# A change to a kernel

A Trainium2 kernel in raw Bass. Each change is traced through the code before it is run; then its result is given, and at the end why.

## The inputs

From the reference program:

~~~python
D_MODEL = 1024
BATCH = 1
SEQ = 128
DEPTH = 1
DEC_BATCH = 1
DEC_SEQ = 2048
PAST_LEN = 128
GRID_W = 64
D_MIX = D_MODEL
D_ATT = D_MIX // 2
D_CONV = D_MIX - D_ATT
HEAD_DIM = 64
V_DIM = 2 * HEAD_DIM
N_ATT_HEADS = D_ATT // V_DIM
CONV_W = 3
ROPE_FREQS = HEAD_DIM // 4
ROPE_BASE = 10000.0
Q_BLOCK = 128
EPS = 1e-6
SPLITS = (D_ATT, D_ATT, D_ATT, D_ATT, D_CONV, D_CONV, D_CONV, D_CONV)
D_IN = sum(SPLITS)
kernel_name = "hymba_diffattn_shortconv_dit_step"
_drawn_inputs = setup_inputs
def setup_inputs(seed: int = 0) -> dict:
    key = jax.random.key(seed)
    ks = jax.random.split(key, 20)
    f = jnp.float32
    nrm = lambda k, s, sc: jax.random.normal(k, s, f) * sc
    return {
        "x_prompt": nrm(ks[0], (BATCH, SEQ, D_MODEL), 1.0),
        "x_sample": nrm(ks[1], (DEC_BATCH, DEC_SEQ, D_MODEL), 1.0),
        "cache_k": nrm(ks[2], (DEC_BATCH, DEPTH, PAST_LEN, N_ATT_HEADS, 2, HEAD_DIM), 1.0),
        "cache_v": nrm(ks[3], (DEC_BATCH, DEPTH, PAST_LEN, N_ATT_HEADS, V_DIM), 1.0),
        "c": nrm(ks[4], (DEC_BATCH, D_MODEL), 1.0),
        "c_ctx": nrm(ks[5], (D_MODEL,), 1.0),
        "norm_w": 1.0 + nrm(ks[6], (DEPTH, D_MODEL), 0.02),
        "w_ada": nrm(ks[7], (DEPTH, D_MODEL, 3 * D_MODEL), 0.5 * D_MODEL ** -0.5),
        "b_ada": nrm(ks[8], (DEPTH, 3 * D_MODEL), 0.02),
        "w_in": nrm(ks[9], (DEPTH, D_MODEL, D_IN), D_MODEL ** -0.5),
        "q_norm_w": 1.0 + nrm(ks[10], (DEPTH, HEAD_DIM), 0.02),
        "k_norm_w": 1.0 + nrm(ks[11], (DEPTH, HEAD_DIM), 0.02),
        "lambda_q1": nrm(ks[12], (DEPTH, HEAD_DIM), 0.1),
        "lambda_k1": nrm(ks[13], (DEPTH, HEAD_DIM), 0.1),
        "lambda_q2": nrm(ks[14], (DEPTH, HEAD_DIM), 0.1),
        "lambda_k2": nrm(ks[15], (DEPTH, HEAD_DIM), 0.1),
        "subln_w": 1.0 + nrm(ks[16], (DEPTH, V_DIM), 0.02),
        "conv_w": nrm(ks[17], (DEPTH, CONV_W, D_CONV), CONV_W ** -0.5),
        "conv_b": nrm(ks[18], (DEPTH, D_CONV), 0.02),
        "w_out": nrm(ks[19], (DEPTH, D_MIX, D_MODEL), D_MIX ** -0.5),
    }
def setup_inputs(seed=0):
    import zlib
    import numpy as np
    out = dict(_drawn_inputs(seed))
    spreads = {}
    factors = {'cache_k': 8.0,
     'cache_v': 8.0,
     'norm_w': 2.843,
     'q_norm_w': 8.0,
     'k_norm_w': 2.739,
     'lambda_q1': 8.0,
     'lambda_k1': 4.597,
     'lambda_q2': 64.0,
     'lambda_k2': 8.0,
     'subln_w': 64.0,
     'conv_b': 26.682}
    for name, (base, spread) in spreads.items():
        noise = np.random.default_rng([zlib.crc32(name.encode()), seed]).standard_normal(out[name].shape)
        drawn = base * np.exp(spread * noise) if base else spread * noise
        out[name] = __import__('jax').numpy.asarray(drawn.astype(out[name].dtype))
    for name, factor in factors.items():
        out[name] = (out[name] * factor).astype(out[name].dtype)
    return out
~~~

## The kernel

This version passes the check below. Parts that the changes do not touch are left out, as marked.

~~~python
import math
from contextlib import ExitStack
import numpy as np
import concourse.bass as bass
from concourse import mybir
F32 = mybir.dt.float32
F32R = mybir.dt.float32r
ALU = mybir.AluOpType
ACT = mybir.ActivationFunctionType
AX = mybir.AxisListType
P = 128
D = 1024
DJ = D // P
SAMPLE, PROMPT, CACHE = 2048, 128, 128
T = SAMPLE + PROMPT
KEYS = SAMPLE + CACHE
KCOLS = KEYS + PROMPT
H = 4
HD = 64
N = 512
NG = -(-T // N)
GW = -(-T // (NG * 64)) * 64
GROUPS = [(g * GW, min(GW, T - g * GW)) for g in range(NG)]
# ... lines 24 to 27 left out
XN = len(XGROUPS)
KT = KEYS // P
# ... lines 30 to 33 left out
QK_UNITS = 2 * NG
CV = 5
CV_UNITS = CV * NG
QT = SAMPLE // P
NORM_AT = {2: 0, 4: 1, 5: 2, 6: 3}
ITS = H * QT // 4
TGROUPS = [(0, 4), (4, 4), (8, 4), (12, 4), (16, 1)]
PIECES = [(0, 1024), (1024, SAMPLE), (SAMPLE, KEYS)]
# ... lines 42 to 48 stand in the diff
    if isinstance(value, int) and value <= 0:
        return
    eng.wait_ge(sem, value)
def hymba_layer(nc, a):
# ... lines 53 to 57 left out
    with ctx:
        def sb(name, shape, dt=F32, c=ctx):
            return c.enter_context(nc.sbuf_tensor(name, shape, dt))
        def sem(name):
            return ctx.enter_context(nc.semaphore(name))
        ps = ctx.enter_context(nc.psum_tensor("ps", [P, 8, N], F32))
        cst = sb("cst", [P, 3, P])
        ident, ones, blk = cst[:, 0], cst[:, 1], cst[:, 2]
# ... lines 66 to 71 left out
        xss = sb("xss", [P, XN, 2])
# ... lines 73 to 85 left out
        cb = sb("cb", [P, D])
        cw = sb("cw", [P, 4])
        with ExitStack() as actx:
# ... lines 89 to 92 left out
                craw = sb("craw", [P, H * P], F32, mctx)
            hT = sb("hT", [P, 2, DJ, T], F32R, actx)
# ... lines 95 to 100 stand in the diff
        with ExitStack() as bctx:
            kb = sb("kb", [P, 2, 2, KEYS], F32R, bctx)
            qb = sb("qb", [P, 4, 2, 2, P], F32R, bctx)
            e1 = sb("e1", [P, 2, KEYS], F32, bctx)
            e0 = sb("e0", [P, 4, KEYS], F32, bctx)
# ... lines 106 to 123 left out
        with ExitStack() as cctx:
            atr = sb("atr", [P, H, N], F32, cctx)
            csr = sb("csr", [P, 4, N], F32, cctx)
            sb("pad0", [P, 2 * KEYS - 8 * N], F32, cctx)
            mixc0 = sb("mixc0", [P, 2, H, N], F32R, cctx)
# ... lines 129 to 135 stand in the diff
            sb("pad4", [P, 2 * KEYS - 8 * N], F32, cctx)
            xr0 = sb("xr0", [P, DJ, N], F32, cctx)
            sb("pad5", [P, 2 * KEYS - 8 * N], F32, cctx)
# ... lines 139 to 147 stand in the diff
        vhi, vlo = scr[:, 6656:7168], scr[:, 7168:7680]
        vout = [vhi, vlo]
        cosT, sinT = scr[:, 0:T], scr[:, T:2 * T]
        qsq, qhi, qlo = ([scr[:, 2 * T + (2 * i + b) * N:2 * T + (2 * i + b + 1) * N] for b in range(2)] for i in range(3))
        qrs, qzn, qt1, qt2 = ([qx[:, 2 * i + b] for b in range(2)] for i in range(4))
        sig = scr[:, 0:2 * N].rearrange("p (b n) -> p b n", b=2)
        gs, ccs, cc_, chi, clo = (scr[:, i * N:(i + 1) * N] for i in range(2, 7))
        ub = scr[:, 7 * N:7 * N + SAMPLE + 2]
        up = scr[:, 7 * N + SAMPLE + 2:7 * N + SAMPLE + 2 + PROMPT + 2]
        g0 = 7 * N + SAMPLE + PROMPT + 4
        gcb = scr[:, g0:g0 + T]
        def useq(tg):
            c0, n = GROUPS[tg]
            return [(ub, c0, slice(0, n))] if tg < TG else [(ub, c0, slice(0, SPLIT)), (up, 0, slice(SPLIT, n))]
        def behind(tg):
            return (GROUPS[tg][0] - 1 if tg else 0), (T if tg == TG else GROUPS[tg][0] + GROUPS[tg][1] - 1)
# ... lines 164 to 170 left out
        s_gate = [sem(f"s_gate{i}") for i in range(2)]
        sc_zero = sem("sc_zero")
# ... lines 173 to 179 stand in the diff
        mod_tr = sem("mod_tr")
        s_raw2 = [sem(f"s_raw2{i}") for i in range(2)]
# ... lines 182 to 192 left out
        sq_ready = sem("sq_ready")
# ... lines 194 to 201 left out
        w_lo = sem("w_lo")
        z_mm = sem("z_mm")
        z_used = sem("z_used")
# ... lines 205 to 208 left out
        sh_ready = sem("sh_ready")
        p_t1 = sem("p_t1")
# ... lines 211 to 251 left out
        c_at = sem("c_at")
        c_ga = sem("c_ga")
# ... lines 254 to 259 stand in the diff
        c_y1 = sem("c_y1")
        c_y2 = sem("c_y2")
# ... lines 262 to 267 left out
        V_UNITS = TILES
        QK0 = V_UNITS
        CV0 = V_UNITS + H * QK_UNITS
# ... lines 271 to 277 stand in the diff
        def r32(ap):
            return ap.bitcast(F32R)
        def v_tiles(g):
            return range(max(0, 2 * g - 3), 2 * g - 1) if g < XN else range(2 * g - 3, TILES)
        def trbank(g):
            cnt = TGROUPS[g][1]
            return ps[:, 5 + g % 2, 0:cnt * P] if g < 4 else ps[:, 4, 2 * P:(2 + cnt) * P]
        @block.sync
        def _(sp):
            def load_w(c, buf):
                sp.dma_start(raw[:, buf], a["w_in"][c]).then_inc(s_raw[buf], 16)
# ... lines 289 to 291 left out
            def load_ada(hf):
                sp.dma_start(wad[:, hf], a["w_ada"][4 * hf:4 * hf + 4].rearrange("n p j c -> p n j c"))\
# ... lines 294 to 300 stand in the diff
            load_xt(0)
            load_ada(0)
# ... lines 303 to 306 left out
            load_w(0, 0)
            load_w(1, 1)
# ... lines 309 to 317 stand in the diff
                sp.dma_start(spill["k"][:, hl, :, T:KCOLS].rearrange("h p t -> p h t"),
                             src.rearrange("p (h t) -> p h t", h=H)).then_inc(stored, 16)
# ... lines 320 to 337 stand in the diff
                    sp.wait_ge(hlo_ready, XN)
                    sp.dma_start(scr[:, 0:2 * T], a["rope"]).then_inc(s_rope, 16)
                for t in v_tiles(g):
                    sp.wait_ge(z_used, t + 1)
# ... lines 342 to 344 left out
            for h in range(H):
                for u in range(QK_UNITS):
                    c0, n = GROUPS[u % NG]
# ... lines 348 to 356 stand in the diff
                    sp.wait_ge(q_lo, QK_UNITS * h + u + 1)
                    dst = spill["k"] if u < NG else spill["q"]
                    for hl, src in ((0, qhi), (1, qlo)):
                        sp.dma_start(dst[h, hl, :, c0:c0 + n], src[u % 2][:, 0:n]).then_inc(q_stored[u % 2], 16)
# ... lines 361 to 367 left out
            def load_k(head):
                for hl in range(2):
                    for k0, k1, c0 in ((0, SAMPLE, 0), (SAMPLE, KEYS, T)):
# ... lines 371 to 389 left out
            def load_prompt_v():
# ... lines 391 to 404 stand in the diff
                for hl, src in ((0, chi), (1, clo)):
                    sp.dma_start(spill["cv"][f, hl, :, c0:c1], src[:, 0:c1 - c0]).then_inc(stored, 16)
# ... lines 407 to 410 left out
            for f in range(H):
                c = CVC + CV * f
# ... lines 413 to 431 stand in the diff
                        load_w(c + 6, 1)
                    if tg == TG and f + 1 < H:
                        sp.wait_ge(w_lo, c + 6)
                        load_w(c + 7, 0)
                    if not (f == H - 1 and tg == TG):
                        store_conv(f, tg)
                    if f == H - 1 and tg < TG:
                        if tg == 0:
                            sp.wait_ge(stored, 32 + 32 * NG * f)
                            for i in range(2):
                                sp.wait_ge(v_stored[i], 16 * ((TILES + 1 - i) // 2))
                                sp.wait_ge(q_stored[i], 32 * H * QK_UNITS // 2)
                        sp.wait_ge(z_mm, CV0 + CV_UNITS * f + CV * (tg + 1))
# ... lines 445 to 451 stand in the diff
            first_keys(GROUPS[TG][0], SAMPLE, GROUPS[TG][0], s_k)
            first_keys(SAMPLE, KEYS, T, s_k)
# ... lines 454 to 460 left out
            def load_wo(n):
                wait(sp, c_wlo, n - 1)
                sp.dma_start(worw[:, n % 2], a["w_out"][n]).then_inc(c_raw[n % 2], 16)
            def load_att(tg):
                c0, n = GROUPS[tg]
                wait(sp, c_lo, 4 * tg)
# ... lines 467 to 470 left out
                sp.dma_start(atr[:, :, 0:n], spill["att"][:, :, c0:c0 + n].rearrange("h p t -> p h t")).then_inc(c_at, 16)
# ... lines 472 to 474 left out
            def load_mix(tg):
                c0, n = GROUPS[tg]
                par = tg % 2
                wait(sp, o_mm, DJ * (tg - 1))
# ... lines 479 to 481 left out
            def load_x(tg):
                c0, n = GROUPS[tg]
                par = tg % 2
                wait(sp, o_used, DJ * (tg - 1))
# ... lines 486 to 527 left out
        def _(pool):
            pool.memset(sc[:], 0.0).then_inc(sc_zero, 1)
            pool.memset(eps[:], EPS).then_inc(zr_ready, 1)
            pool.memset(lamc[:, 0:1], 1.0).then_inc(p_t1, 1)
            pool.wait_ge(s_rope, 16)
            def qk_unit(h, u, unit=True, lo=True):
                k = QK_UNITS * h + u
                b = u % 2
                if unit:
                    n = GROUPS[u % NG][1]
                    t1, t2 = qt1[b][:, 0:n], qt2[b][:, 0:n]
                    cols = slice(GROUPS[u % NG][0], GROUPS[u % NG][0] + n)
                    if u == NG + 1:
                        pool.wait_ge(aux_stored, 16 * (h + 2))
                    pool.wait_ge(z_used, QK0 + k + 1)
                    wait(pool, q_hi, k - 1)
                    wait(pool, q_lo, k - 1)
                    pool.tensor_tensor(t1, qzn[b][:, 0:n], cosT[:, cols], ALU.mult).then_inc(p_t1, 1)
                    pool.wait_ge(sh_ready, k + 1)
                    pool.tensor_tensor(t2, t2, sinT[:, cols], ALU.mult).then_inc(p_t2, 1)
                    pool.wait_ge(p_t1, 1 + k + 1)
                    pool.wait_ge(p_t2, k + 1)
                    pool.tensor_tensor(t1, t1, t2, ALU.add).then_inc(zr_ready, 1)
                if lo:
                    n = GROUPS[(u - 1) % NG][1]
                    pool.wait_ge(q_hi, k)
                    if u > 2 or not isinstance(h, int) or h > 0:
                        pool.wait_ge(q_stored[1 - b], 32 * (5 * h + (u - 3) // 2 + 1))
                    pool.tensor_tensor(r32(qlo[1 - b][:, 0:n]), qt1[1 - b][:, 0:n], qhi[1 - b][:, 0:n], ALU.subtract)\
                        .then_inc(q_lo, 1)
# ... lines 558 to 593 left out
        def _(pe):
            def spread(g):
                pe.wait_ge(dg_ready, g + 1)
                wait(pe, xn_ready, g - 1)
# ... lines 598 to 600 left out
            def passes(out, slot_of, rhs_of, parts=None, ready=0, factors=None):
                todo = [(0, 0), (0, 1), (1, 0)]
                for i, (l, r) in enumerate(todo):
                    if parts and i in (0, 2):
                        pe.wait_ge(parts[i // 2], ready)
                    if parts and ready == 1 and i < 2:
                        pe.wait_ge((w_hi, w_lo)[i], 4)
# ... lines 608 to 612 left out
                mm.then_inc(z_mm, 1)
# ... lines 614 to 626 left out
            for hf in range(4):
                pe.wait_ge(s_wada[hf], 16)
                columns(ps[:, hf, :], lambda j: wad[:, hf, :, j, :]).then_inc(mod_mm, 1)
# ... lines 630 to 634 left out
            for g in range(XN):
                for t in range(2 * g, min(2 * g + 2, TILES)):
                    wait(pe, z_used, t - 4)
# ... lines 638 to 644 left out
            def qk_sums(k, u):
                n = GROUPS[u % NG][1]
                pe.wait_ge(sq_ready, XN + k + 1)
                wait(pe, std_ready, XN + k - 1)
                pe.matmul(ps[:, 5 + (XN + u) % 2, 0:n], blk, qsq[u % 2][:, 0:n], start=True, stop=True)\
                    .then_inc(sum_mm, 1)
            def qk_unit(h, u, last=True):
                c0, n = GROUPS[u % NG]
                k = QK_UNITS * h + u
                if u % NG == 0:
                    pe.wait_ge(w_lo, QKC + 2 * h + u // NG + 1)
                pe.wait_ge(z_used, QK0 + k - 4)
                passes(ps[:, (QK0 + u) % BANKS, 0:n], lambda l, j: w[:, 4 if u < NG else 0, l, j, :],
                       lambda r, j: hT[:, r, j, c0:c0 + n])
                if last:
                    qk_sums(k - 1, (u - 1) % QK_UNITS)
# ... lines 661 to 666 left out
            with pe.Fori(0, H) as f:
                for tg in range(NG):
                    c0, n = GROUPS[tg]
                    for s in range(CV):
                        if tg == 0:
                            pe.wait_ge(w_lo, CVC + CV * f + s + 1)
                        pe.wait_ge(z_used, CV0 + CV_UNITS * f + CV * tg + s - 4)
# ... lines 674 to 694 left out
            def transposes(n, t, g):
# ... lines 696 to 702 left out
                if g == 1:
                    wait(pe, t_dve, n)
                else:
                    wait(pe, t_act, {0: 4 * n - 1, 2: 4 * n + 1, 3: 4 * n + 2, 4: 4 * n}[g])
# ... lines 707 to 725 left out
            def step(it, t, sc=True, tr=True, tr_last=True, pv=True):
                n = 4 * it + t
                for p in range(4):
                    if sc:
# ... lines 730 to 737 left out
                        wait(pe, exp_done, 4 * n + p - 1)
# ... lines 739 to 744 left out
                    if pv:
                        half = t % 2
                        b = t // 2
                        if p == 1 - half:
                            pe.wait_ge(s_v[half], (32 if half else 16) * ((it + 3) // 4))
                            if half == 0:
                                pe.wait_ge(t_act, 4 * (n - 3) + 3)
                                wait(pe, att_evac, 2 * it - (2 if t == 0 else 1))
# ... lines 753 to 758 left out
                    if sc and p == 1:
                        wait(pe, expc_done, n)
                        wait(pe, t_act, 4 * (n - S_TR))
                        scores(it, t, ps[:, 4, 0:P], 0, SAMPLE, KEYS)
                        scores(it, t, ps[:, 4, P:2 * P], 1, SAMPLE, KEYS).then_inc(s_ctx, 1)
            pe.wait_ge(z_used, ALL)
# ... lines 765 to 775 left out
                        prompt_product()
            with pe.Fori(2, ITS) as it:
# ... lines 778 to 784 stand in the diff
                else:
                    bank = 6 + k % 2
                    if k == H:
                        pe.wait_ge(t_dve, NT)
                    elif k == H + 1:
# ... lines 790 to 796 stand in the diff
                if half == 0:
                    if tg == 0:
# ... lines 799 to 832 left out
        def _(act):
# ... lines 834 to 838 left out
            def w_split(c, buf, slot, ordinal):
                act.wait_ge(s_raw[buf], 16 * ordinal)
                act.activation(w[:, slot, 0], raw[:, buf], ACT.Copy).then_inc(w_hi, 1)
            def v_hi(t):
                act.wait_ge(z_mm, t + 1)
                if t < 2:
                    act.wait_ge(stored, 32)
                else:
# ... lines 847 to 855 stand in the diff
                act.activation(modr[:, hf * N:(hf + 1) * N], ps[:, hf, :], ACT.Copy).then_inc(mod_cp, 1)
            def x_root(g):
                m = XGROUPS[g][1] // P
                act.wait_ge(sq_ready, g + 1)
                act.activation(xsd[:, g, 0:m], xss[:, g, 0:m], ACT.Sqrt, scale=1.0 / D, bias=eps[:]).then_inc(std_ready, 1)
# ... lines 861 to 873 left out
            for g in range(XN):
# ... lines 875 to 889 left out
                if 1 <= g < XN - 2:
                    x_square(g + 2)
# ... lines 892 to 898 stand in the diff
            for i in range(2):
                act.wait_ge(v_stored[i], 16 * ((TILES + 1 - i) // 2))
            act.wait_ge(aux_stored, 16)
            def qk_unit(h, u, sq=True, root=True, hi=True):
                k = QK_UNITS * h + u
                b = u % 2
                if sq:
                    n = GROUPS[u % NG][1]
                    act.wait_ge(z_mm, QK0 + k + 1)
                    act.wait_ge(sum_mm, XN + k - 1)
                    act.activation(qsq[b][:, 0:n], ps[:, (QK0 + u) % BANKS, 0:n], ACT.Square).then_inc(sq_ready, 1)
                if root:
                    n = GROUPS[(u - 1) % NG][1]
                    act.wait_ge(sum_mm, XN + k)
                    act.wait_ge(z_used, QK0 + k - 2)
                    act.activation(qrs[1 - b][:, 0:n], ps[:, 5 + (XN + u - 1) % 2, 0:n], ACT.Sqrt,
                                   scale=1.0 / HD, bias=eps[:]).then_inc(std_ready, 1)
                if u == 1 and sq:
                    act.wait_ge(z_mm, QK0 + QK_UNITS * h)
                    w_split(QKC + 2 * h + 1, 1, 0, 2 + h)
                if u == 6:
                    act.wait_ge(z_mm, QK0 + QK_UNITS * h + NG)
                    w_split(QKC + 2 * h + 2, 0, 4, 3 + h)
                if hi:
                    n = GROUPS[(u - 2) % NG][1]
                    act.wait_ge(zr_ready, 1 + k - 1)
                    if u > 3 or not isinstance(h, int) or h > 0:
                        act.wait_ge(q_stored[b], 32 * (5 * h + (u - 4) // 2 + 1))
# ... lines 927 to 941 stand in the diff
                    n = GROUPS[tg][1]
                    for s in range(2):
# ... lines 944 to 955 stand in the diff
                    w_split(0, 1, CV_SLOT[1], 8 + 2 * f)
# ... lines 957 to 961 left out
            def prompt_hi():
                act.wait_ge(pr_mm, 2)
                act.activation(atp[:].rearrange("p h t -> p (h t)"), ps[:, 7, :], ACT.Copy).then_inc(pr_a, 1)
            def prompt_out():
                act.wait_ge(pr_mm, 3)
                act.activation(pro[:], ps[:, 7, :], ACT.Copy).then_inc(pr_a, 1)
# ... lines 968 to 973 left out
            def tr_act(n, t, g):
                j0, cnt = TGROUPS[g]
                act.wait_ge(t_mm, 5 * n + g + 1)
                if g == 0 and t % 2 == 0:
                    wait(act, pv_mm, n - 2)
                act.activation(at[:, t // 2, j0:j0 + cnt, (t % 2) * P:(t % 2 + 1) * P],
                               trbank(g).rearrange("p (j q) -> p j q", j=cnt), ACT.Copy).then_inc(t_act, 1)
            def att_out(it, t):
                pb = 1 if t == 0 else 0
                act.wait_ge(pv_mm, 4 * it + t - S_PV)
                wait(act, att_stored[pb], 16 * (it - (2 if t == 0 else 1)))
                act.activation(atto[:, pb], ps[:, 7, pb * 2 * P:(pb + 1) * 2 * P], ACT.Copy).then_inc(att_evac, 1)
# ... lines 986 to 999 left out
            def step(it, t, sc=True, tr=True, tr_last=True, out=True, scale=True, after=False):
                n = 4 * it + t
                b = t % 2
                for p in range(4):
# ... lines 1004 to 1006 left out
                    if sc and p == 3:
                        act.wait_ge(mxc_done, n + 1)
                        wait(act, a1_ready, n - 1)
                        for mc in range(2):
                            dst = e0[:, t] if mc == 0 else e1[:, b]
                            em = act.activation(dst[:, SAMPLE:KEYS], ps[:, 4, mc * P:(mc + 1) * P], ACT.Exp,
                                                bias=stt[:, b, 0, 3 * mc + 2:3 * mc + 3],
                                                accum_out=stt[:, b, 1, 3 * mc + 2:3 * mc + 3])
                        em.then_inc(expc_done, 1)
                    if sc:
                        act.wait_ge(mx_done, 4 * n + p + 1)
                        if p == 0:
                            wait(act, t_mm, 5 * (n - 3))
                        if p == 2:
                            wait(act, a_ready, n - 1)
                        dst = e0[:, t] if m == 0 else e1[:, b]
                        act.activation(dst[:, c * 1024:(c + 1) * 1024],
                                       ps[:, 2 * c:2 * c + 2, :].rearrange("p c n -> p (c n)"), ACT.Exp,
                                       bias=stt[:, b, 0, 3 * m + c:3 * m + c + 1],
                                       accum_out=stt[:, b, 1, 3 * m + c:3 * m + c + 1]).then_inc(exp_done, 1)
# ... lines 1027 to 1032 left out
                    if tr and p < 3:
                        tr_act(n - S_TR, (t - S_TR) % 4, p)
# ... lines 1035 to 1040 stand in the diff
                        fm = act.activation(stt[:, b, 3, 3 * m:3 * m + 3], stt[:, b, 0, 3 * m:3 * m + 3], ACT.Exp,
                                            scale=-1.0, bias=stt[:, b, 5, 2 + m:3 + m])
                    fm.then_inc(f_done, 1)
            def square(tg, h):
                n = GROUPS[tg][1]
                k = H * tg + h
                if h == 0:
# ... lines 1048 to 1053 stand in the diff
                act.wait_ge(c_sum, k + 1)
                bank = k if tg == 0 else 6 + k % 2
                act.activation(csr[:, k % 4, 0:n], ps[:, bank, 0:n], ACT.Sqrt, scale=1.0 / P, bias=eps[:])\
                    .then_inc(c_std, 1)
            def mix_hi(tg, h):
                n = GROUPS[tg][1]
                k = H * tg + h
                act.wait_ge(c_y2, k + 1)
                wait(act, o_mm, DJ * (tg - 1))
                act.activation(mixa[tg % 2][:, 0, h, 0:n], cy[:, k % 2, 0:n], ACT.Copy).then_inc(c_hi, 1)
            for it in range(4):
                for t in range(4):
                    n = 4 * it + t
                    step(it, t, tr=n >= S_TR, tr_last=n > S_TR, out=n >= S_OUT and t % 2 == 0, scale=n >= 1)
# ... lines 1068 to 1074 stand in the diff
                    if WO0 <= n < WO0 + DJ:
                        wo_hi(n - WO0)
            with act.Fori(4, ITS) as it:
# ... lines 1078 to 1094 left out
        def _(dve):
# ... lines 1096 to 1105 left out
            dve.tensor_tensor(lamt[:, 4:5], lamt[:, 3:4], lamt[:, 2:3], ALU.subtract).then_inc(lam_ch, 1)
            dve.wait_ge(lam_ch, 6)
            dve.tensor_scalar(lamc[:, 1:2], lamt[:, 4:5], -LAM_INIT, None, ALU.add).then_inc(lam_ch, 1)
            def cache_lo(i):
                dve.wait_ge(hi_ready, i + 1)
                dve.tensor_tensor(r32(vlo), craw[:], vhi, ALU.subtract).then_inc(lo_ready, 1)
            cache_lo(0)
            def w_split(c, buf, slot, src=raw):
                dve.wait_ge(w_hi, c + 1)
                dve.tensor_tensor(w[:, slot, 1], src[:, buf], f32(w[:, slot, 0]), ALU.subtract).then_inc(w_lo, 1)
            def x_recip(g):
# ... lines 1117 to 1120 left out
                wait(dve, sum_mm, g - 1)
# ... lines 1122 to 1144 left out
            for c in range(2, 4):
                w_split(c, c % 2, c, raw2)
            for g in range(XN):
# ... lines 1148 to 1152 left out
                dve.tensor_tensor(hT[:, 1, :, c0:c0 + n], x, f32(hT[:, 0, :, c0:c0 + n]), ALU.subtract)\
                    .then_inc(hlo_ready, 1)
                if g < 2:
                    x_recip(g + 1)
                if g + 1 < XN:
# ... lines 1158 to 1164 stand in the diff
                n = GROUPS[u % NG][1]
                comp = 1 - u // NG
                k = QK_UNITS * h + u
                b = u % 2
                rs, zn = qrs[b][:, 0:n], qzn[b][:, 0:n]
                dve.wait_ge(std_ready, XN + k + 1)
                dve.reciprocal(rs, rs).then_inc(rstd_ready, 1)
                dve.wait_ge(rstd_ready, XN + k + 1)
                wait(dve, p_t1, k)
                wait(dve, sh_ready, k - 1)
                dve.scalar_tensor_tensor(zn, ps[:, (QK0 + u) % BANKS, 0:n], qks[:, comp:comp + 1], rs,
                                         ALU.mult, ALU.mult).then_inc(z_used, 1)
                wait(dve, zr_ready, k)
                dve.wait_ge(z_used, QK0 + k + 1)
                dve.tensor_copy(tick[:], eps[:])
                dve.stream_shuffle(qt2[b][:, 0:n], zn, [i ^ 16 for i in range(32)]).then_inc(sh_ready, 1)
                if u == 1:
                    w_split(QKC + 2 * h + 1, 1, 0)
                if u == 6:
# ... lines 1184 to 1193 stand in the diff
            for i, z in enumerate((ub[:, 0:1], ub[:, SAMPLE + 1:SAMPLE + 2], up[:, 0:1], up[:, PROMPT + 1:PROMPT + 2])):
                dve.memset(z, 0.0).then_inc(cvc, 1)
# ... lines 1196 to 1217 left out
            def conv_lo(f, tg):
# ... lines 1219 to 1221 left out
                dve.tensor_tensor(r32(clo[:, 0:c1 - c0]), cc_[:, 0:c1 - c0], chi[:, 0:c1 - c0], ALU.subtract)\
                    .then_inc(cvc, 1)
            def conv_group(f, tg):
                for i in range(3):
                    conv_tap(f, tg, i)
                conv_gate(f, tg)
# ... lines 1228 to 1250 stand in the diff
                    z0 = CV0 + CV_UNITS * f + CV * tg
                    z = [ps[:, (CV0 + s) % BANKS, 0:n] for s in range(CV)]
                    dve.wait_ge(sig_ready, 2 * (NG * f + tg) + 1)
                    dve.wait_ge(aux_stored, 16 * (1 + H) + 16 * (NG * f + tg))
                    dve.tensor_tensor(gs[:, 0:n], z[0], sig[:, 0, 0:n], ALU.mult).then_inc(z_used, 1)
                    dve.wait_ge(sig_ready, 2 * (NG * f + tg) + 2)
                    g = gcb[:, c0:c0 + n]
                    dve.tensor_tensor(g, z[1], sig[:, 1, 0:n], ALU.mult).then_inc(z_used, 1)
                    dve.wait_ge(z_mm, z0 + 3)
                    dve.wait_ge(z_used, z0 + 2)
                    dve.tensor_tensor(g, z[2], g, ALU.mult).then_inc(z_used, 1)
                    if tg == TG and not last:
                        w_split(CVC + CV * f + CV, 0, CV_SLOT[0])
                    dve.wait_ge(z_mm, z0 + 4)
                    dve.tensor_copy(ccs[:, 0:n], z[3]).then_inc(z_used, 1)
                    dve.wait_ge(z_mm, z0 + 5)
                    dve.wait_ge(z_used, z0 + 4)
# ... lines 1268 to 1270 left out
                    um.then_inc(z_used, 1)
                    if tg == TG and not last:
                        w_split(CVC + CV * f + CV + 1, 1, CV_SLOT[1])
                    dve.wait_ge(z_used, z0 + 5)
                    if tg == 0:
# ... lines 1276 to 1284 stand in the diff
                                          ALU.add).then_inc(mod_ch, 1)
            for f in range(H):
# ... lines 1287 to 1290 left out
            scores_p = maps(ps[:, 5:7, :].rearrange("p c n -> p (c n)"))
# ... lines 1292 to 1297 left out
            def prompt_shift():
                dve.wait_ge(pr_v, 1)
                dve.tensor_tensor(maps(ep[:]), scores_p, wide(stp[:, 0]), ALU.subtract).then_inc(pr_v, 1)
# ... lines 1301 to 1320 left out
            def wo_lo(n):
                dve.wait_ge(c_whi, n + 1)
                dve.tensor_tensor(wo[:, n, 1], worw[:, n % 2], f32(wo[:, n, 0]), ALU.subtract).then_inc(c_wlo, 1)
            def tr_dve(n, t):
                j0, cnt = TGROUPS[3]
                dve.wait_ge(t_mm, 5 * n + 4)
                if t % 2 == 0:
                    wait(dve, pv_mm, n - 2)
# ... lines 1329 to 1339 left out
            def step(it, t, sc=True, den=True, comb=True, tr_last=True):
                n = 4 * it + t
                b = t % 2
                for p in range(4):
                    m, c = p // 2, p % 2
                    if sc:
                        dve.wait_ge(s_pair, 4 * n + p + 1)
                        if p == 0:
                            wait(dve, coef_done, n - 1)
# ... lines 1349 to 1378 left out
                    if sc and p == 2:
                        dve.wait_ge(s_ctx, n + 1)
                        dve.tensor_reduce(stt[:, b, 0, 2:6:3], ps[:, 4, 0:2 * P].rearrange("p (m k) -> p m k", m=2), AX.X,
                                          ALU.max, negate=True).then_inc(mxc_done, 1)
                    if p == 1 and isinstance(n, int) and WO0 < n <= WO0 + DJ:
                        wo_lo(n - WO0 - 1)
                    if p == 2 and comb:
# ... lines 1386 to 1391 stand in the diff
                rs, y = csr[:, k % 4, 0:n], cy[:, k % 2, 0:n]
# ... lines 1393 to 1397 left out
                dve.scalar_tensor_tensor(y, atr[:, h, 0:n], sublns[:], rs, ALU.mult, ALU.mult).then_inc(c_y1, 1)
# ... lines 1399 to 1408 left out
            def mix_lo(tg, h):
# ... lines 1410 to 1412 left out
                dve.tensor_tensor(mixa[tg % 2][:, 1, h, 0:n], cy[:, k % 2, 0:n], f32(mixa[tg % 2][:, 0, h, 0:n]),
                                  ALU.subtract).then_inc(c_lo, 1)
# ... lines 1415 to 1430 left out
            for tg in range(NG):
                c0, n = GROUPS[tg]
                for o in range(DJ):
# ... lines 1434 to 1437 left out
                    wait(dve, o_st[o % 4], 16 * (2 * tg + o // 4))
                    for v, cols in ((0, slice(0, n)),) if tg < TG else ((0, slice(0, SPLIT)), (1, slice(SPLIT, n))):
                        ym = dve.scalar_tensor_tensor(yo[:, o % 4, cols], ps[:, k % 4, cols], mod[:, 16 + o, v:v + 1],
# ... lines 1441 to 1446 stand in the diff
                            mix_lo(tg + 1, H - 1)
def _rope_tables():
# ... lines 1449 to 1517 left out
~~~

## The check

Each version is built for the chip and then run in the instruction-level simulator with its race detector on. The run must end, and the outputs must be finite and agree with the reference within bounds. A version can fail by a data race, a semaphore race, a deadlock, NaN or inf, wrong values, a read of memory that it has not written, or a refusal by the build. The simulator fills memory that was never written with NaN and refuses most reads of bytes that still belong to an earlier tile.

## Change 1, to the kernel above

~~~diff
--- before.py
+++ after.py
@@ -42,7 +42,7 @@
 PARTS = [(1, 1024, 1536), (1, 1536, SAMPLE), (2, SAMPLE, KEYS)]
 S_COMB, S_TR, S_PV, S_OUT = 1, 2, 4, 6
 GATE_ROWS = [(v, o) for v in range(2) for o in range(-1, DJ)]
-GATE_CUT = [0, 5, 9, 14, 18]
+GATE_CUT = [0, 6, 12, 18, 18]
 NT = H * QT
 WO0 = 5
 def wait(eng, sem, value):
@@ -95,6 +95,7 @@
             with ExitStack() as qctx:
                 sb("pad2", [P, 2, 2, DJ, P], F32, qctx)
                 qx = sb("qx", [P, 8, N], F32, qctx)
+                xt1 = sb("xt1", [P, 2, D], F32, qctx)
             w = sb("w", [P, 5, 2, DJ, P], F32R, actx)
             raw = sb("raw", [P, 2, DJ, P], F32, actx)
             scr = sb("scr", [P, 8000], F32, actx)
@@ -129,7 +130,8 @@
             gar = sb("gar", [P, H, N], F32, cctx)
             sb("pad1", [P, 2 * KEYS + 16 * P - 12 * N], F32, cctx)
             cy = sb("cy", [P, 2, N], F32, cctx)
-            sb("pad2a", [P, KEYS - 2 * N], F32, cctx)
+            csh = sb("csh", [P, 2, N], F32R, cctx)
+            sb("pad2a", [P, KEYS - 4 * N], F32, cctx)
             yo = sb("yo", [P, 4, N], F32, cctx)
             sb("pad3", [P, KEYS - 4 * N], F32, cctx)
             mixa0 = sb("mixa0", [P, 2, H, N], F32R, cctx)
@@ -139,9 +141,11 @@
             mixc1 = sb("mixc1", [P, 2, H, N], F32R, cctx)
             mixa1 = sb("mixa1", [P, 2, H, N], F32R, cctx)
             xr1 = sb("xr1", [P, DJ, N], F32, cctx)
+            csl = sb("csl", [P, 2, N], F32R, cctx)
+            onesr = sb("onesr", [P, P], F32R, cctx)
         mixc, mixa, xr = (mixc0, mixc1), (mixa0, mixa1), (xr0, xr1)
         xs = scr[:, 0:4096].rearrange("p (b j t) -> p b j t", b=2, j=DJ)
-        xt = scr[:, 4096:6144].rearrange("p (i d) -> p i d", i=2)
+        xt = [scr[:, 4096:6144].rearrange("p (i d) -> p i d", i=2), xt1]
         dg = scr[:, 6144:6656].rearrange("p (b i t) -> p b i t", b=2, i=2)
         def xbuf(g):
             return xs[:, g % 2, :, 0:XGROUPS[g][1]]
@@ -173,7 +177,7 @@
         sel_ready = sem("sel_ready")
         g_sig = sem("g_sig")
         g_done = sem("g_done")
-        s_xt = sem("s_xt")
+        s_xt = [sem(f"s_xt{i}") for i in range(2)]
         dg_ready = sem("dg_ready")
         s_raw = [sem(f"s_raw{i}") for i in range(2)]
         mod_cp = sem("mod_cp")
@@ -254,6 +258,9 @@
         c_mix = [sem(f"c_mix{i}") for i in range(2)]
         c_x = [sem(f"c_x{i}") for i in range(2)]
         c_sq = sem("c_sq")
+        c_sqh = sem("c_sqh")
+        c_sql = sem("c_sql")
+        c_one = sem("c_one")
         c_sum = sem("c_sum")
         c_std = sem("c_std")
         c_rs = sem("c_rs")
@@ -271,7 +278,7 @@
         ALL = CV0 + H * CV_UNITS
         CHUNKS = 32
         QKC, CVC = 4, 12
-        CV_SLOT = [4, 1, 2, 3, 0]
+        CV_SLOT = [4, 1, 0, 2, 3]
         CV_RAW = [0, 1, 0, 1, 0]
         def f32(ap):
             return ap.bitcast(F32)
@@ -294,7 +301,8 @@
                     .then_inc(s_wada[hf], 16)
             def load_xt(g):
                 c0, n = XGROUPS[g]
-                sp.dma_start(xt[:, 0:n // P], a["xtok"][c0:c0 + n].rearrange("(i p) d -> p i d", p=P)).then_inc(s_xt, 16)
+                sp.dma_start(xt[g % 2][:, 0:n // P], a["xtok"][c0:c0 + n].rearrange("(i p) d -> p i d", p=P))\
+                    .then_inc(s_xt[g % 2], 16)
             def load_xs(g):
                 c0, n = XGROUPS[g]
                 sp.dma_start(xbuf(g), a["xT"][:, :, c0:c0 + n]).then_inc(s_x[g % 2], 16)
@@ -309,9 +317,10 @@
             for i in range(2):
                 sp.dma_start(raw2[:, i], a["w_in"][2 + i]).then_inc(s_raw2[i], 16)
             load_xs(0)
-            sp.wait_ge(sq_ready, 1)
             load_xt(1)
             load_xs(1)
+            sp.wait_ge(sq_ready, 1)
+            load_xt(2)
             sp.wait_ge(hi_ready, 1)
             sp.wait_ge(lo_ready, 1)
             for hl, src in ((0, vhi), (1, vlo)):
@@ -320,18 +329,16 @@
             sp.wait_ge(mod_cp, 4)
             sp.wait_ge(mod_tr, 4)
             sp.wait_ge(w_lo, 4)
-            sp.wait_ge(sq_ready, 2)
-            load_xt(2)
             for g in range(1, XN + 1):
                 if g + 1 < XN:
                     sp.wait_ge(hlo_ready, g)
                     load_xs(g + 1)
                 if g + 2 < XN:
-                    sp.wait_ge(sq_ready, g + 2)
+                    sp.wait_ge(sq_ready, g + 1)
                     load_xt(g + 2)
                 if 2 <= g <= 3:
                     load_w(g + 2, g % 2)
-                if g == 5:
+                if g == 8:
                     sp.wait_ge(w_lo, 5)
                     load_w(6, 0)
                 if g == XN:
@@ -348,9 +355,15 @@
                     if u == 2:
                         sp.wait_ge(w_lo, 6 + 2 * h)
                         load_w(7 + 2 * h, 1)
-                    if u == 7:
+                    if u == (7 if h < H - 1 else 5):
                         sp.wait_ge(w_lo, 7 + 2 * h)
                         load_w(8 + 2 * h, 0)
+                    if h == H - 1 and u == 6:
+                        sp.wait_ge(w_lo, CVC + 2)
+                        load_w(CVC + 3, 1)
+                    if h == H - 1 and u == 7:
+                        sp.wait_ge(w_lo, CVC + 3)
+                        load_w(CVC + 4, 0)
                     sp.wait_ge(q_hi, QK_UNITS * h + u + 1)
                     if u == NG - 1:
                         sp.dma_start(a["new_k"][h], qt1[u % 2][:, SPLIT:n]).then_inc(aux_stored, 16)
@@ -391,14 +404,13 @@
                 sp.dma_start(vp[:], spill["v"][:, :, TILES - 1].rearrange("h p e -> p h e")).then_inc(s_vp, 16)
             def load_gate(i):
                 f = next(f for f in range(H) if i < GATE_CUT[f + 1])
-                r = i - GATE_CUT[f]
-                if r < 2:
+                if i - GATE_CUT[f] < 2:
                     sp.wait_ge(w_lo, CVC + CV * (f + 1))
                 else:
                     sp.wait_ge(g_done, i - 1)
                 v, o = GATE_ROWS[i]
                 src = a["c_rows"][:, v] if o < 0 else a["w_gate"][o]
-                sp.dma_start(raw[:, r % 2].rearrange("p j t -> p (j t)"), src).then_inc(s_gate[r % 2], 16)
+                sp.dma_start(raw[:, i % 2].rearrange("p j t -> p (j t)"), src).then_inc(s_gate[i % 2], 16)
             def store_conv(f, tg):
                 c0, c1 = behind(tg)
                 sp.wait_ge(cvc, 4 + 6 * (NG * f + tg) + 6)
@@ -413,19 +425,16 @@
                 for tg in range(NG):
                     c0, n = GROUPS[tg]
                     if tg == 0:
-                        sp.wait_ge(w_lo, c + 2)
-                        load_w(c + 3, 1)
-                        sp.wait_ge(w_lo, c + 3)
-                        load_w(c + 4, 0)
-                        load_gate(GATE_CUT[f])
-                        load_gate(GATE_CUT[f] + 1)
+                        if f > 0:
+                            sp.wait_ge(w_lo, c + 2)
+                            load_w(c + 3, 1)
+                            sp.wait_ge(w_lo, c + 3)
+                            load_w(c + 4, 0)
+                    if tg < 3:
+                        for i in range(GATE_CUT[f] + 2 * tg, min(GATE_CUT[f] + 2 * tg + 2, GATE_CUT[f + 1])):
+                            load_gate(i)
                     sp.wait_ge(z_used, CV0 + CV_UNITS * f + CV * tg + 1)
                     sp.dma_start(spill["ga"][f, :, c0:c0 + n], gs[:, 0:n]).then_inc(aux_stored, 16)
-                    if tg == 1:
-                        load_gate(GATE_CUT[f] + 2)
-                    if tg == 2:
-                        for i in range(GATE_CUT[f] + 3, GATE_CUT[f + 1]):
-                            load_gate(i)
                     if tg == 3 and f + 1 < H:
                         sp.wait_ge(g_done, GATE_CUT[f + 1])
                         load_w(c + 5, 0)
@@ -445,7 +454,8 @@
                         first_keys(c0, c0 + n, c0, s_k0 if tg < TG - 1 else s_k)
                         if tg > 0:
                             load_q(tg - 1, 0, (tg - 1) * P)
-                        if tg == 3:
+                        if tg == 1:
+                            sp.wait_ge(w_lo, CHUNKS)
                             sp.wait_ge(g_done, GATE_CUT[H])
                             load_prompt()
             sp.wait_ge(z_mm, ALL)
@@ -778,7 +788,12 @@
                 for t in range(4):
                     step(it, t)
             def csums(k, n):
-                pe.wait_ge(c_sq, k + 1)
+                if k < H:
+                    pe.wait_ge(c_sq, k + 1)
+                else:
+                    pe.wait_ge(c_sql, k - H + 1)
+                    if k == H:
+                        pe.wait_ge(c_one, 1)
                 if k < H:
                     pe.wait_ge(exp_done, 4 * NT)
                     bank = k
@@ -790,7 +805,11 @@
                         pe.wait_ge(att_evac, NT // 2)
                     else:
                         pe.wait_ge(c_std, k - 1)
-                pe.matmul(ps[:, bank, 0:n], ones, csr[:, k % 4, 0:n], start=True, stop=True).then_inc(c_sum, 1)
+                if k < H:
+                    pe.matmul(ps[:, bank, 0:n], ones, csr[:, k % 4, 0:n], start=True, stop=True).then_inc(c_sum, 1)
+                else:
+                    pe.matmul(ps[:, bank, 0:n], onesr[:], csh[:, k % 2, 0:n], start=True, stop=False)
+                    pe.matmul(ps[:, bank, 0:n], onesr[:], csl[:, k % 2, 0:n], start=False, stop=True).then_inc(c_sum, 1)
             def out_half(tg, o, half):
                 n = GROUPS[tg][1]
                 k = DJ * tg + o
@@ -847,9 +866,9 @@
                     act.wait_ge(v_stored[t % 2], 16 * (t // 2))
                 act.activation(vout[t % 2], ps[:, t % BANKS, :], ACT.Copy).then_inc(z_used, 1)
             def x_square(g):
-                act.wait_ge(s_xt, 16 * (g + 1))
+                act.wait_ge(s_xt[g % 2], 16 * (g // 2 + 1))
                 for i in range(XGROUPS[g][1] // P):
-                    sq = act.activation(xt[:, i], xt[:, i], ACT.Square, accum_out=xss[:, g, i:i + 1])
+                    sq = act.activation(xt[g % 2][:, i], xt[g % 2][:, i], ACT.Square, accum_out=xss[:, g, i:i + 1])
                 sq.then_inc(sq_ready, 1)
             def mod_copy(hf):
                 act.wait_ge(mod_mm, hf + 1)
@@ -892,7 +911,7 @@
                     x_root(g + 2)
                 for t in tiles[-1:]:
                     v_hi(t)
-                if g == 3:
+                if g == 6:
                     w_split(4, 0, 4, 2)
             for t in v_tiles(XN):
                 v_hi(t)
@@ -927,15 +946,22 @@
                     act.activation(r32(qhi[b][:, 0:n]), qt1[b][:, 0:n], ACT.Copy).then_inc(q_hi, 1)
             for u in range(QK_UNITS):
                 qk_unit(0, u, root=u > 0, hi=u > 1)
-            with act.Fori(1, H) as h:
+            with act.Fori(1, H - 1) as h:
                 for u in range(QK_UNITS):
                     qk_unit(h, u)
-            w_split(CVC + 1, 1, CV_SLOT[1], 6)
+            for u in range(QK_UNITS):
+                qk_unit(H - 1, u)
+                if u == 7:
+                    w_split(CVC + 1, 1, CV_SLOT[1], 6)
+            act.wait_ge(z_mm, CV0)
+            w_split(CVC + 2, CV_RAW[2], CV_SLOT[2], 7)
             qk_unit(H, 0, sq=False)
+            act.wait_ge(z_used, CV0)
+            w_split(CVC + 3, CV_RAW[3], CV_SLOT[3], 7)
             qk_unit(H, 1, sq=False, root=False)
             act.wait_ge(q_lo, H * QK_UNITS)
             def conv(f, last):
-                for s in range(2, CV):
+                for s in range(CV - 1 if isinstance(f, int) and f == 0 else 2, CV):
                     act.wait_ge(z_mm, CV0 + CV_UNITS * f - 4 + s)
                     w_split(0, CV_RAW[s], CV_SLOT[s], {2: 7 + 3 * f, 3: 7 + 2 * f, 4: 8 + 3 * f}[s])
                 for tg in range(NG):
@@ -944,12 +970,11 @@
                         act.wait_ge(z_mm, CV0 + CV_UNITS * f + CV * tg + s + 1)
                         act.wait_ge(z_used, CV0 + CV_UNITS * f + CV * (tg - 1) + s + 1)
                         act.activation(sig[:, s, 0:n], ps[:, (CV0 + s) % BANKS, 0:n], ACT.Sigmoid).then_inc(sig_ready, 1)
-                    if tg == 0 and f % 2 == 0:
-                        i = GATE_CUT[f]
-                        act.wait_ge(s_gate[0], 16 * sum(1 for e in range(H) for r in range(GATE_CUT[e + 1] - GATE_CUT[e])
-                                                        if r % 2 == 0 and GATE_CUT[e] + r <= i))
-                        wait(act, g_done, i)
-                        act.activation(cb[:], raw[:, 0].rearrange("p j t -> p (j t)"), ACT.Sigmoid).then_inc(g_sig, 1)
+                    for i in range(GATE_CUT[f] + 2 * tg, min(GATE_CUT[f] + 2 * tg + 2, GATE_CUT[f + 1])):
+                        if GATE_ROWS[i][1] < 0:
+                            act.wait_ge(s_gate[i % 2], 16 * (i // 2 + 1))
+                            wait(act, g_done, i)
+                            act.activation(cb[:], raw[:, i % 2].rearrange("p j t -> p (j t)"), ACT.Sigmoid).then_inc(g_sig, 1)
                 if not last:
                     w_split(0, 0, CV_SLOT[0], 9 + 3 * f)
                     act.wait_ge(z_mm, CV0 + CV_UNITS * f + CV_UNITS - 3)
@@ -1035,6 +1060,8 @@
                     if after and p == 0:
                         for h in range(H):
                             square(0, h)
+                    if p == 2 and isinstance(n, int) and n == 3:
+                        prompt_hi()
                 if sc:
                     act.wait_ge(gm_done, n + 1)
                     for m in range(2):
@@ -1048,6 +1075,10 @@
                     act.wait_ge(c_at, 16 * (tg + 1))
                 wait(act, c_y1, k - 3)
                 act.activation(csr[:, k % 4, 0:n], atr[:, h, 0:n], ACT.Square).then_inc(c_sq, 1)
+                if tg > 0:
+                    if k >= H + 2:
+                        act.wait_ge(c_sum, k - 1)
+                    act.activation(csh[:, k % 2, 0:n], atr[:, h, 0:n], ACT.Square).then_inc(c_sqh, 1)
             def root(tg, h):
                 n = GROUPS[tg][1]
                 k = H * tg + h
@@ -1068,7 +1099,6 @@
                     if n == 1:
                         prompt_exp()
                     if n == 3:
-                        prompt_hi()
                         prompt_out()
                     if n == 4:
                         act.wait_ge(aux_stored, 16 * (1 + H + H * NG + 1))
@@ -1158,7 +1188,7 @@
                     normalize(g + 1)
                 if 1 <= g < XN - 2:
                     x_recip(g + 2)
-                if g == 3:
+                if g == 6:
                     w_split(4, 0, 4)
             dve.wait_ge(lam_ch, 7)
             def qk_unit(h, u):
@@ -1184,10 +1214,19 @@
                     w_split(QKC + 2 * h + 2, 0, 4)
             for u in range(QK_UNITS):
                 qk_unit(0, u)
-            with dve.Fori(1, H) as h:
+            with dve.Fori(1, H - 1) as h:
                 for u in range(QK_UNITS):
                     qk_unit(h, u)
-            w_split(CVC + 1, 1, CV_SLOT[1])
+            for u in range(QK_UNITS):
+                qk_unit(H - 1, u)
+                if u == 7:
+                    w_split(CVC + 1, 1, CV_SLOT[1])
+                if u == 8:
+                    w_split(CVC + 2, CV_RAW[2], CV_SLOT[2])
+            dve.wait_ge(p_t1, 1 + H * QK_UNITS)
+            dve.wait_ge(sh_ready, H * QK_UNITS)
+            w_split(CVC + 3, CV_RAW[3], CV_SLOT[3])
+            w_split(CVC + 4, CV_RAW[4], CV_SLOT[4])
             dve.wait_ge(q_lo, H * QK_UNITS)
             for i in range(2):
                 dve.wait_ge(q_stored[i], 32 * H * QK_UNITS // 2)
@@ -1228,23 +1267,20 @@
                 conv_hi(f, tg)
                 conv_lo(f, tg)
             def gate_row(i):
-                f = next(f for f in range(H) if i < GATE_CUT[f + 1])
-                r = i - GATE_CUT[f]
                 v, o = GATE_ROWS[i]
-                rows = raw[:, r % 2].rearrange("p j t -> p (j t)")
+                rows = raw[:, i % 2].rearrange("p j t -> p (j t)")
                 if o < 0:
                     dve.wait_ge(g_sig, v + 1)
                     dve.tensor_tensor(cb[:], cb[:], rows, ALU.mult).then_inc(g_done, 1)
                 else:
-                    dve.wait_ge(s_gate[r % 2], 16 * sum(1 for e in range(H) for q in range(GATE_CUT[e + 1] - GATE_CUT[e])
-                                                        if q % 2 == r % 2 and GATE_CUT[e] + q <= i))
+                    dve.wait_ge(s_gate[i % 2], 16 * (i // 2 + 1))
                     dve.wait_ge(g_done, i)
                     dve.tensor_tensor_reduce(rows, rows, cb[:], 1.0, 0.0, ALU.mult, ALU.add,
                                              mod[:, 16 + o, v:v + 1]).then_inc(g_done, 1)
             def conv(f, last):
                 dve.wait_ge(cvc, 4 + 6 * NG * f)
                 dve.tensor_copy(cw[:, 0:4], taps[:, bass.ds(4 * f, 4)]).then_inc(tapped, 1)
-                for s in range(2, CV):
+                for s in [] if isinstance(f, int) and f == 0 else range(2, CV):
                     w_split(CVC + CV * f + s, CV_RAW[s], CV_SLOT[s])
                 for tg in range(NG):
                     c0, n = GROUPS[tg]
@@ -1276,9 +1312,9 @@
                         dve.wait_ge(tapped, f + 1)
                     if not (last and tg == TG):
                         conv_group(f, tg)
-                    for i in ([0], [1, 2], range(3, GATE_CUT[f + 1] - GATE_CUT[f]), [], [])[tg]:
-                        gate_row(GATE_CUT[f] + i)
-                    if last and tg == 3:
+                    for i in range(GATE_CUT[f] + 2 * tg, min(GATE_CUT[f] + 2 * tg + 2, GATE_CUT[f + 1])):
+                        gate_row(i)
+                    if last and tg == 0:
                         dve.wait_ge(g_done, GATE_CUT[H])
                         dve.tensor_tensor(mod[:, 16:24], mod[:, 16:24],
                                           b_ada[:, 16:24].rearrange("p (n o) -> p n o", o=1).to_broadcast([P, DJ, 2]),
@@ -1386,6 +1422,15 @@
                         combine(n - S_COMB, (t - S_COMB) % 4)
                     if isinstance(n, int) and (n, p) in PROMPT_AT:
                         PROMPT_AT[n, p]()
+            def square_lo(tg, h):
+                n = GROUPS[tg][1]
+                k = H * tg + h
+                dve.wait_ge(c_sq, k + 1)
+                dve.wait_ge(c_sqh, k - H + 1)
+                if k >= H + 2:
+                    dve.wait_ge(c_sum, k - 1)
+                dve.tensor_tensor(csl[:, k % 2, 0:n], csr[:, k % 4, 0:n], f32(csh[:, k % 2, 0:n]), ALU.subtract)\
+                    .then_inc(c_sql, 1)
             def norm(tg, h, mine=False):
                 n = GROUPS[tg][1]
                 k = H * tg + h
@@ -1441,6 +1486,10 @@
                                                       xr[tg % 2][:, o, cols], ALU.mult, ALU.add)
                     ym.then_inc(o_used, 1)
                     if tg + 1 < NG:
+                        if tg == 0 and o == 0:
+                            dve.tensor_copy(onesr[:], ones).then_inc(c_one, 1)
+                        if o + 1 in NORM_AT:
+                            square_lo(tg + 1, NORM_AT[o + 1])
                         if o in NORM_AT:
                             norm(tg + 1, NORM_AT[o])
                         elif o == DJ - 1:
~~~

### Trace

1. Hunks in order.
 - `GATE_CUT` becomes 6, 6, 6, 0 rows per f.
 - `xt1` is added after `pad2` and `qx`, under `w`.
 - `csh` is carved out of `pad2a`; `csl` and `onesr` go after `xr1`.
 - `xt` and `s_xt` become lists of two.
 - `c_sqh`, `c_sql`, `c_one` are new semaphores.
 - `CV_SLOT` becomes [4,1,0,2,3].
 - The SP loads of xt, chunk 6, chunks 14 to 16, the gate rows and the prompt move.
 - PE `csums` uses two F32R matmuls from k = 4.
 - ACT and DVE peel head H-1, split chunks 13 to 16 earlier, and split chunk 4 at g == 6.
 - `square` also writes `csh`; `square_lo` writes `csl`; `prompt_hi` moves into step 3 at p == 2.

2. Layout under `w`. `pad2` is 4096 words, `qx` 4096 and `xt1` 2048, together 10240. `w` is 5·2·8·128 = 10240. So slots 0 and 1 are `pad2`. Slot 2 hi is `qrs`, slot 2 lo is `qzn`, slot 3 hi is `qt1`, slot 3 lo is `qt2`, and slot 4 is `xt1`. The space does not grow.

3. Does chunk 4 land on a live `xt1`? T = 2176 in pieces of two tiles gives nine x groups, consistent with `v_tiles`; odd groups end at 7. `x_square(7)` is issued in ACT loop g = 5, and the split now stands at g == 6. `x_root(7)` waits `sq_ready` 8 before it. DVE's lo write follows `w_hi`. The order holds through those semaphores.

4. xt counts. `load_xt(2)` reuses buffer 0 after `sq_ready` 1, and group 3 reuses buffer 1 after `sq_ready` 2 (`g + 1` at g = 1). In the middle, group 6 waits `sq_ready` 5, meaning group 4 is squared. Last, group 8 waits 7, meaning group 6 is squared. The wait `16 * (g // 2 + 1)` is 80 for group 8, which is the fifth load on `s_xt[0]`. No later load can fill an earlier wait.

5. SP at g == 8 waits `w_lo` 5. DVE's g = 6 step needs xs group 7, issued at SP g = 6, and ACT's `v_hi(10)` needs `v_stored[0]` 80, met by tile 8, stored at g = 5. Neither needs SP past g = 7, so there is no cycle here.

6. Head 3 on SP. At u = 5 SP waits `w_lo` 13, from DVE unit 6. That unit needs root 6 in ACT unit 7, and ACT unit 6's hi needs units 0 and 2 stored. All are available with unit 4 stored. At u = 6 it waits 14: DVE unit 7 needs ACT's split after its unit 7, whose hi needs units 1 and 3 stored. At u = 7 it waits 15: chunk 14 is split on ACT after unit 9, whose hi of unit 7 waits `q_stored[1]` 32·18, units 1, 3, 5. Unit 5 has been stored. `z_mm` CV0 needs PE unit 9, which needs `z_used` QK0+35. Pool's lo of 7 needs unit 5 stored too. The chain moves.

7. After that, ACT `qk_unit(H, 0)` waits 32·19 on buffer 0 (through unit 6, stored). `z_used` CV0 comes from DVE unit 9, which follows only the split of 14. `qk_unit(H, 1)` wants unit 7 stored, and SP stores it once `w_lo` is 15. DVE's `p_t1` 41 needs Pool unit 9, which needs `q_hi` and `q_lo` 38. No cycle is found.

8. Raw ordinals. Buffer 1 holds 1, 5, 7, 9, 11, 13, 15: chunk 13 is sixth, 15 seventh. Buffer 0 holds 0, 4, 6, 8, 10, 12, 14, 16: chunk 14 is seventh, 16 eighth (`8 + 3 * f`). The code's 6, 7, 7, 8 match. Each load waits the `w_lo` of the buffer's former chunk.

9. Slots under the new order. Slot 0 (chunk 14) still holds head 3's q weights; `act.wait_ge(z_mm, CV0)` ends those reads. Slot 2 hi is `qrs`, last read by the normalising op, closed by `z_used` CV0. Slot 2 lo is `qzn`, read by Pool's cosine product and DVE's shuffle, closed by `p_t1` 1+40 and `sh_ready` 40. Slot 3 hi is `qt1`; ACT writes it in `conv(0)` after `q_lo` 40. Slot 3 lo is written by DVE behind `w_hi` 17, which carries that wait. DVE skips `range(2, CV)` for f = 0, and the count reaches 17 once. For f = 1, the `z_mm` waits go by s, not by slot, so the permutation does not disturb them.

10. Gate rows. First: 0 and 1 wait `w_lo` 17. Row 2 waits `g_done` 1, row 3 waits 2, both from DVE's tg = 0. Middle: row 9 is the second c row, at f = 1, tg = 1. ACT waits `s_gate[1]` 80 and `g_done` 9, DVE does row 8 first, and SP issues row 9 after `g_done` 8. Last: row 17 is in f = 2, tg = 2, and `load_w(c + 5, 0)` waits 18. For f = 3 the ranges are empty, and the `mod` addition waits 18.

11. `load_prompt` now runs at f = 3, tg = 1 behind `w_lo` 32 and `g_done` 18, which free both raw buffers. Its destinations are left out.

12. Phase C. `csh` plus the new `pad2a` is KEYS - 2N, the old size, so `yo` does not move. `csl` and `onesr` add 1152 words behind `xr1`. What lies there in the earlier layout, and where `wo` begins, are left out.

13. `square` for k = 6 waits `c_sum` 5, so sum 4 has read `csh[0]`; that sum waited `c_sql`, so DVE's read ended too. `square_lo` waits `c_sqh` and the same `c_sum` before writing `csl`. `root` overwrites `csr` only after `c_sum` k+1, behind DVE's read. `csr[k % 4]` is guarded by `c_y1`. `onesr` is written once, and PE waits `c_one` at k = 4.

14. Legality. Both matmul operands are F32R, the output is 448 or 384 columns in one bank, and start and stop form one group. The Trainium skill's PSUM page says the first matmul clears the bits and the second adds. High part plus residual keeps the sum precise.

15. Could `square_lo` close a cycle? It stands at o = 1, 3, 4, 5, one output before each `norm` except h = 1, which has its lo at o = 3 and norm at o = 4. A cycle would arise if PE placed the sum ahead of the output that DVE awaits, or if ACT placed square h = 3 ahead of root h = 0. Those placements are left out, so this stays a risk, not a finding.

16. `prompt_hi` at n = 3, p = 2 follows `tr_act` at p = 2. PE's step 3, p = 3 wants `exp_done` 14 and transposes already copied, so PE is not held by ACT's pause. The position of the second product is left out.

17. Weighing. No printed line fails. The riskiest new access is chunk 15's write over `qrs` and `qzn`; `act.wait_ge(z_used, CV0)` and the `p_t1` and `sh_ready` waits close it. Residual doubt is a deadlock around `square_lo` or an overlap behind `xr1`. The forecast is a pass.

Verdict before the run: it passes the check (chance of passing: 73 in 100).

### Result

The version passed the check. It also gave the right result on a Trainium2 chip.

## Why change 1 passed

A near version failed with a semaphore race:

~~~text
SemaphoreRace: Activation (I-5438) waits for semaphore $113 s_xt >= 16, which can be met by SP (I-55) (incremented it to 16) and also by SP (I-66) (incremented it to 32): on hardware the wait may pass after either.
~~~

From that version to this one:

~~~diff
--- before.py
+++ after.py
@@ -178,5 +178,5 @@
         g_sig = sem("g_sig")
         g_done = sem("g_done")
-        s_xt = sem("s_xt")
+        s_xt = [sem(f"s_xt{i}") for i in range(2)]
         dg_ready = sem("dg_ready")
         s_raw = [sem(f"s_raw{i}") for i in range(2)]
@@ -302,5 +302,6 @@
             def load_xt(g):
                 c0, n = XGROUPS[g]
-                sp.dma_start(xt[g % 2][:, 0:n // P], a["xtok"][c0:c0 + n].rearrange("(i p) d -> p i d", p=P)).then_inc(s_xt, 16)
+                sp.dma_start(xt[g % 2][:, 0:n // P], a["xtok"][c0:c0 + n].rearrange("(i p) d -> p i d", p=P))\
+                    .then_inc(s_xt[g % 2], 16)
             def load_xs(g):
                 c0, n = XGROUPS[g]
@@ -866,5 +867,5 @@
                 act.activation(vout[t % 2], ps[:, t % BANKS, :], ACT.Copy).then_inc(z_used, 1)
             def x_square(g):
-                act.wait_ge(s_xt, 16 * (g + 1))
+                act.wait_ge(s_xt[g % 2], 16 * (g // 2 + 1))
                 for i in range(XGROUPS[g][1] // P):
                     sq = act.activation(xt[g % 2][:, i], xt[g % 2][:, i], ACT.Square, accum_out=xss[:, g, i:i + 1])
~~~

The easiest place to break was the first pair of `xt` loads. The earlier kernel put `sp.wait_ge(sq_ready, 1)` between `load_xt(0)` and `load_xt(1)`, so one counter was enough: ACT had passed its wait for 16 before load 1 was issued. The change issues load 1 without that wait, into the second buffer.

With a single `s_xt`, the near version's ACT wait for 16 could be met by either SP increment, to 16 or to 32, as the message says. I-55 and I-66 are likely loads 0 and 1. The DMA skill page gives the chip rule: DMAs in flight on one semaphore can mix their partial completions, so each in-flight slot needs its own. The near version on a chip is not run.

Here `.then_inc(s_xt[g % 2], 16)` pairs with `act.wait_ge(s_xt[g % 2], 16 * (g // 2 + 1))`. Load 2 shares counter 0 with load 0, but is issued after `sq_ready` 1, which ACT raises only after its wait for 16. Load 3 follows `sq_ready` 2 in the same way, and load 8 follows 7, with group 8 waiting for 80. So no counter has two `xt` loads in flight.

The trace in hindsight. Step 4 decided it: it counted the loads per parity and closed with "No later load can fill an earlier wait", which rules out the near version's fault. It did not mention that the old kernel's removed wait had protected the shared counter.

Step 15 is false in "except h = 1, which has its lo at o = 3 and norm at o = 4". `NORM_AT` is {2: 0, 4: 1, 5: 2, 6: 3}, so the lo parts stand at o = 1, 3, 4, 5, each one output before its norm, h = 1 included.

Steps 11, 12, 15 and 16 left points to lines not printed: the prompt destinations, the space behind `xr1`, the placement of sums and squares, and the second product. The pass found no deadlock or overlap there in the simulator, and the chip gave the right result.

To carry over. When a change removes the wait between two DMA loads that count on one semaphore, check that each load in flight that has a wait of its own has its own counter, and that a counter's next load is issued only after the consumer has passed its previous wait, or after the increments which that wait counts.
